# A change to a kernel

A Trainium2 kernel in Tile for eight cores. Each change is traced through the code before it is run; then its result is given, and at the end why.

## The inputs

From the reference program:

~~~python
D_MODEL = 2048
BATCH = 1
SEQ = 1024
DEPTH = 1
D_MIX = D_MODEL
D_BRANCH = D_MIX // 4
RWKV_HEAD = 64
RWKV_HEADS = D_BRANCH // RWKV_HEAD
RWKV_LORA_W = 64
RWKV_LORA_A = 64
RWKV_GN_EPS = 64e-5
ATT_HEAD = 64
ATT_Q_HEADS = D_BRANCH // ATT_HEAD
ATT_KV_HEADS = 2
ATT_GROUP = ATT_Q_HEADS // ATT_KV_HEADS
WINDOW = 128
ATT_BLOCK = WINDOW
NEG_INF = -1e30
POOL_WINDOWS = (2, 4, 8, 16)
POOL_GROUPS = len(POOL_WINDOWS)
POOL_CH = D_BRANCH // POOL_GROUPS
SGU_CHUNK = 128
SGU_GROUPS = 4
SGU_CH = D_BRANCH // SGU_GROUPS
LN_EPS = 1e-5
NORM_EPS = 1e-6
A_COLS = 3 * D_BRANCH + RWKV_LORA_W + RWKV_LORA_A
B_COLS = D_BRANCH + 2 * ATT_KV_HEADS * ATT_HEAD
C_COLS = D_BRANCH
D_COLS = 2 * D_BRANCH
G_COLS = D_MIX
D_IN = A_COLS + B_COLS + C_COLS + D_COLS + G_COLS
SPLITS = (A_COLS, A_COLS + B_COLS, A_COLS + B_COLS + C_COLS, A_COLS + B_COLS + C_COLS + D_COLS)
kernel_name = 'hybrid_parallel_rwkv7_swa_pool_sgu'
_first_inputs = setup_float32
~~~

The reference program's inputs, by name, type and shape, before any split over the cores:

~~~text
x: bfloat16 [1, 1024, 2048]
pre_norm_w: bfloat16 [1, 2048]
post_norm_w: bfloat16 [1, 2048]
w_in: bfloat16 [1, 2048, 6016]
shift_mu: bfloat16 [1, 1664]
rwkv_w0: bfloat16 [1, 512]
rwkv_w_up: bfloat16 [1, 64, 512]
rwkv_a0: bfloat16 [1, 512]
rwkv_a_up: bfloat16 [1, 64, 512]
rwkv_k_k: bfloat16 [1, 512]
rwkv_k_a: bfloat16 [1, 512]
rwkv_r_k: bfloat16 [1, 8, 64]
rwkv_ln_w: bfloat16 [1, 512]
rwkv_ln_b: bfloat16 [1, 512]
attn_sinks: bfloat16 [1, 8]
pool_w: bfloat16 [1, 4, 128, 128]
pool_scale: bfloat16 [1, 512]
sgu_norm_w: bfloat16 [1, 512]
sgu_w: bfloat16 [1, 4, 128, 128]
sgu_b: bfloat16 [1, 4, 128]
w_out: bfloat16 [1, 2048, 2048]
~~~

## The kernel

This version passes the check below. Parts that the changes do not touch are left out, as marked.

~~~python
import numpy as np
import ml_dtypes
import concourse.bass as bass
from concourse import mybir
from concourse.replica_groups import get_dma_mask_from_physical, logical_to_physical_core_id
BF = mybir.dt.bfloat16
F32 = mybir.dt.float32
I32 = mybir.dt.int32
OP = mybir.AluOpType
AF = mybir.ActivationFunctionType
AX = mybir.AxisListType
MUL, ADD, SUB, MAX = OP.mult, OP.add, OP.subtract, OP.max
GROUPS = [list(range(8))]
H = slice(64, 128)
LO = slice(0, 64)
T = 1024
ORDERED = {mybir.EngineType.PE, mybir.EngineType.Pool, mybir.EngineType.SP, mybir.EngineType.DVE, mybir.EngineType.Activation}
CW = float(np.exp(-0.5))
class Clock:
    LAT = 0.1
    def __init__(self):
        self.t = {k: 0.0 for k in "TVAP"}
        self.wr, self.touch, self.table = {}, {}, "exp"
    def reset(self, **t):
        self.t.update(t)
        self.wr.clear()
        self.touch.clear()
    @staticmethod
    def where(ap):
        es = mybir.dt.size(ap.dtype) if hasattr(mybir.dt, "size") else (4 if ap.dtype in (F32, I32) else 2)
        dims = list(ap.ap)
        try:
            st, n = int(dims[0][0]), int(dims[0][1])
            off = int(ap.offset)
            p0, c0 = off // st, off % st
            c1 = c0 + sum((int(m) - 1) * int(q) for q, m in dims[1:]) + 1
            return ap.tensor.name, (p0, p0 + n, c0 * es, c1 * es)
        except (TypeError, ValueError):
            return ap.tensor.name, (0, 128, 0, 1 << 30)
    def ready(self, ap):
        name, (a, b, c, d) = self.where(ap[:] if not isinstance(ap, bass.AP) else ap)
        return max([e for (p, q, r, s_, e) in self.wr.get(name, ()) if p < b and a < q and r < d and c < s_], default=0.0) + self.LAT
    def wrote(self, ap, end):
        name, reg = self.where(ap)
        lst = self.wr.setdefault(name, [])
        lst.append(reg + (end,))
        del lst[:-96]
    def note(self, key, op, a, k):
# ... lines 49 to 58 left out
        elif key == "A":
            cost = n / 1.2 + 0.07
            f = str(k.get("func", ""))
            tab = "gelu" if "elu" in f else "exp" if ("Exp" in f or "Tanh" in f) else self.table
            if tab != self.table:
# ... lines 64 to 78 left out
        live = [[g, None] for g in gens]
# ... lines 80 to 96 left out
    def __init__(self, eng, key, clk):
        self._e, self._k, self._c = eng, key, clk
    def __getattr__(self, op):
        f = getattr(self._e, op)
        def call(*a, **k):
            r = f(*a, **k)
            self._c.note(self._k, op, a, k)
            return r
        return call
def input_shard_spec():
    g4 = ("core_a", "core_b")
    return {
        "w_out": (None, None, "hbm"),
        "post_norm_w": (None, "hbm"),
        "pool_w": (None, g4, None, None),
        "sgu_w": (None, g4, None, None),
        "sgu_b": (None, g4, None),
    }
def _consts():
    s = np.arange(128)[:, None]
    t = np.arange(128)[None, :]
    cols = [(s == t)]
    for l in range(7):
        b = 1 << l
        cols.append((s // (2 * b) == t // (2 * b)) & ((s // b) % 2 == 0) & ((t // b) % 2 == 1))
    cols[1:] = [-c.astype(np.float32) for c in cols[1:]]
    cols += [(s <= t), -(s < t).astype(np.float32), (s <= t)]
    return np.concatenate([np.asarray(c, np.float32) for c in cols], axis=1).astype(ml_dtypes.bfloat16)
def _core_table():
    tab = np.zeros((8, 128, 32), np.float32)
    for c in range(8):
        w = 2 << (c // 2)
        tab[c, :, 0] = 1.0 / w
        tab[c, :, 1:17] = w / np.minimum(np.arange(16) + 1, w)
        tab[c, :, 17 + 2 * (c // 2)] = 1.0
        tab[c, :, 18 + 2 * (c // 2)] = 1.0
    return tab
def _bias_table():
    qi = np.arange(128)[:, None]
    sj = np.arange(256)[None, :]
    dist = qi + 128 - sj
    ok = (dist >= 0) & (dist < 128)
    tab = np.zeros((8, 128, 3, 256), ml_dtypes.bfloat16)
    for h in range(8):
        slope = np.float32(2.0 ** (-8.0 * (h + 1) / 8))
        b = np.where(ok, -8 * slope * dist.astype(np.float32), np.float32(-1e30))
        b0 = np.where(ok & (sj >= 128), b, np.float32(-1e30))
        tab[h, :, 0], tab[h, :, 1], tab[h, :, 2] = b0, b, b
    return tab.reshape(8, 128, 768)
def kernel(tc, ins, outs):
    nc = tc.nc
    clk = Clock()
    V, S, P, PE = Eng(nc.vector, "V", clk), Eng(nc.scalar, "A", clk), Eng(nc.gpsimd, "P", clk), Eng(nc.tensor, "T", clk)
    SY = nc.sync
    out = outs[0]
    act = S.activation
    ctab_d = nc.inline_tensor(_core_table(), name="core_tab")
    btab_d = nc.inline_tensor(_bias_table(), name="bias_tab")
# ... lines 155 to 159 left out
    with tc.manual_schedule(engines=ORDERED), pool_ctx as pool, wk_ctx as wk, mm_ctx as pmm, pk_ctx as pwk, \
            nc.allow_non_contiguous_dma(reason="column slices"), nc.allow_low_precision(reason="bf16"):
        def tl(shape, dt=BF, name=None):
            return pool.tile(shape, dt, name=name)
        def wt(shape, dt, tag):
            return wk.tile(shape, dt, name=tag, tag=tag)
        def ps(shape=(128, 512), dt=F32):
            return pwk.tile(list(shape), dt, name="wkp", tag="wkp")
        flags, free, cfg = {}, {}, {"slack": 1.2}
        banks = [pmm.tile([128, 512], F32, name=f"mm{i}") for i in range(4)]
        def on(*aps):
            return lambda: max((clk.ready(a) for a in aps), default=0.0)
        def eng(keys, *aps, slack=None):
            return lambda: max([clk.t[k] - (cfg["slack"] if slack is None else slack) for k in keys] + [clk.ready(a) for a in aps])
        def flag(*names):
            return lambda: max(flags.get(n, 1e8) for n in names)
        def both(*cs):
            return lambda: max(c() for c in cs)
        def mark(name, dt=0.0):
            print('MARK',name,{k:round(v,1) for k,v in clk.t.items()})
            flags[name] = max(clk.t.values()) + dt if dt else 0.0
        def take():
            yield lambda: min(free.values(), default=1e8)
            i = min(free, key=free.get)
            del free[i]
            return i
        def give(i):
            free[i] = clk.touch.get(banks[i][:].tensor.name, 0.0) + clk.LAT
        def bfv(i):
            return banks[i][:].bitcast(BF)
# ... lines 190 to 203 left out
        warm = tl([128, 1], F32, "warm")
        act(out=warm[:], in_=magic[:, 0:1], func=AF.Tanh)
        def wload(dst, col, n):
            SY.dma_start(out=dst, in_=w_in[:, :, bass.ds(pid * 64 + col, n)])
# ... lines 208 to 217 left out
        def hold(dst, src):
            V.tensor_copy(out=dst, in_=src)
        NP = 12
# ... lines 221 to 233 left out
            def pload(col, ap, rows):
                SY.dma_start(out=par_b[rows, col:col + ap.shape[1]], in_=ap)
            def vec(name):
                return ins[name][0, bass.ds(pid * 64, 64)].unsqueeze(1)
# ... lines 238 to 248 left out
        def small_loads_2():
            SY.dma_start(out=par_c[H, 0:1], in_=ins["rwkv_ln_b"][0, bass.ds(pid * 64, 64)].unsqueeze(1))
            SY.dma_start(out=par_c[H, 1:2], in_=ins["sgu_norm_w"][0, bass.ds(pid * 64, 64)].unsqueeze(1))
            SY.dma_start(out=rk2[H, 0:1], in_=ins["rwkv_r_k"][0, bass.ds(pid, 1), :].rearrange("o n -> n o"))
            SY.dma_start(out=cns[:, 128:1408], in_=cns_d[:, 128:1408])
# ... lines 254 to 262 left out
        def param_math():
            V.tensor_copy(out=wup[LO, 1, 0:64], in_=wup[LO, 0, 64:128])
            V.tensor_copy(out=aup[H, 1, 0:64], in_=aup[H, 0, 64:128])
            V.tensor_copy(out=par[:], in_=par_b[:])
            V.tensor_copy(out=par[LO, 0:3], in_=par_b[H, 0:3])
            V.tensor_copy(out=par[LO, 4:8], in_=par_b[H, 4:8])
            V.tensor_scalar(out=hp[:, 0:2], in0=par[:, 4:6], scalar1=0.5, scalar2=None, op0=MUL)
            V.tensor_scalar(out=hp[:, 2:3], in0=par[:, 7:8], scalar1=0.5, scalar2=None, op0=MUL)
            V.tensor_scalar(out=hp[:, 3:4], in0=par[:, 7:8], scalar1=-0.5, scalar2=1.0, op0=MUL, op1=ADD)
            V.tensor_scalar(out=hp[:, 4:8], in0=par[:, 0:4], scalar1=-1.0, scalar2=1.0, op0=MUL, op1=ADD)
        def rsqrt(dst, v, n, tag):
            a = wt([128, n], F32, "rsq_a" + tag)
            V.tensor_scalar(out=a[:].bitcast(I32), in0=v.bitcast(I32), scalar1=1, scalar2=None,
                            op0=OP.arith_shift_right)
            V.tensor_tensor(out=dst.bitcast(I32), in0=magic[:, 0:n], in1=a[:].bitcast(I32), op=SUB)
            for _ in range(2):
                yield eng("V", dst)
                V.tensor_tensor(out=a[:], in0=dst, in1=dst, op=MUL)
                V.scalar_tensor_tensor(out=a[:], in0=a[:], scalar=-0.5, in1=v, op0=MUL, op1=MUL)
                V.scalar_tensor_tensor(out=dst, in0=a[:], scalar=1.5, in1=dst, op0=ADD, op1=MUL)
        def rsqrt1(dst, v):
            a = wt([128, 2], F32, "rsq_1")
            V.tensor_scalar(out=a[:, 0:1].bitcast(I32), in0=v.bitcast(I32), scalar1=1, scalar2=None, op0=OP.arith_shift_right)
            V.tensor_tensor(out=dst.bitcast(I32), in0=magic[:, 0:1], in1=a[:, 0:1].bitcast(I32), op=SUB)
            V.tensor_scalar(out=a[:, 1:2], in0=v, scalar1=-0.5, scalar2=None, op0=MUL)
            for _ in range(2):
                V.tensor_scalar(out=a[:, 0:1], in0=dst, scalar1=a[:, 1:2], scalar2=dst, op0=MUL, op1=MUL)
                V.tensor_scalar(out=dst, in0=a[:, 0:1], scalar1=1.5, scalar2=dst, op0=ADD, op1=MUL)
# ... lines 291 to 306 left out
        junk = arena[:, 4096:5120]
        act(out=junk[:], in_=x_own[:, 0:1024], func=AF.Square, accum_out=ssq[:, 0:1])
        junk2 = arena[:, 5120:6144]
        V.scalar_tensor_tensor(out=junk2[:], in0=x_own[:, 1024:2048], scalar=1.0, in1=x_own[:, 1024:2048],
                               op0=MUL, op1=MUL, accum_out=ssq[:, 1:2])
        ms = tl([128, 1], F32, "ms")
        V.tensor_scalar(out=ms[:], in0=ssq[:, 0:1], scalar1=ssq[:, 1:2], scalar2=2048e-6, op0=ADD, op1=ADD)
# ... lines 314 to 319 left out
        V.tensor_scalar(out=prew[:], in0=prew_b[:], scalar1=float(np.sqrt(2048.0)), scalar2=None, op0=MUL)
        for i in range(4):
# ... lines 322 to 327 left out
            else:
                for a in range(4):
                    act(out=hT[i][:, a, :], in_=pt[:, a, :], func=AF.Copy, scale=prew[:, 4 * i + a:4 * i + a + 1])
        junk_ps = ps()
        for _ in range(9):
            PE.matmul(junk_ps[:], lhsT=ident, rhs=xs[:, 0:512], start=True, stop=True)
        shared = [hq[:], loT[:], kAll[:], vAll[:]] + [st_rx[:]] + [t[:] for t in ba_rx + cd_rx + os_rx]
        with tc.collective(replica_groups=GROUPS, shared_outs=shared, sems=24) as cc:
            sem = list(cc.sems)
            def bcast(dst, src, s, **kw):
                inc = cc.remote_dma_broadcast_einops(dst, src, remote_sem=s, **kw)
                return inc
# ... lines 340 to 345 left out
            def lora():
                plo = ps((128, 128))
                for k in range(16):
                    PE.matmul(plo[:], lhsT=wlo[:, k, :], rhs=hT[k // 4][:, k % 4, :], start=k == 0, stop=k == 15)
                lo_s = tl([128, 128], BF, "lo_s")
                S.copy(out=lo_s[:], in_=plo[:])
                loV = loT[:, 2:2 + T].rearrange("p (r f) -> p r f", r=8)
                i1 = bcast(loV, lo_s[:], sem[4], repeat="R p f -> S p R f")
                cc.wait_inc(sem[4], i1, acquire=[loV])
                hold(wkv[0:1, 0, 0:1], lo_s[0:1, 0:1])
            AR = tl([128, 2, 4, 2, 128], BF, "AR")
# ... lines 357 to 366 left out
            TM = tl([128, 8 * 192 + 64], BF, "TM")
            P.memset(TM[:, 1536:1600], 0.0)
            MT = tl([128, 8 * 64 + 64], BF, "MT")
# ... lines 370 to 372 left out
            QS = tl([128, 1024], BF, "QS")
# ... lines 374 to 380 left out
            def hrhs(k, p):
                return hq[:, 4 * p:4 * p + 4, k // 4, k % 4, :]
            def mmk(acc, w, k, p):
                PE.matmul(acc[:].rearrange("q (b t) -> q b t", b=4), lhsT=w[:, k, :], rhs=hrhs(k, p),
                          start=k == 0, stop=k == 15)
            par_rows = {0: H, 1: LO}
            z1 = tl([128, 3, 512], BF, "z1")
            def evac_z(i, p, src, eng):
                rows = src[1]
                for dst, sc in ((z1[par_rows[p], i, :], hp[rows, 4 + i:5 + i]), (mz[par_rows[p], i, 1:513], par[rows, i:i + 1])):
                    if eng is S:
                        act(out=dst, in_=src[0], func=AF.Copy, scale=sc)
                    else:
                        V.tensor_scalar(out=dst, in0=src[0], scalar1=sc, scalar2=None, op0=MUL)
            a_rk, a_qv = banks[0:2], banks[2:4]
            def first(ws, q):
                for a_, w_, p_ in ws:
                    for k in range(4 * q, 4 * q + 4):
                        mmk(a_, w_, k, p_)
            f_rk = [(a_rk[p], wg["rk"], p) for p in range(2)]
            f_qv = [(a_qv[p], wg["qv"], p) for p in range(2)]
            def own_kv():
# ... lines 403 to 407 left out
                for g in range(2):
                    S.copy(out=k_s[:, 4 * g:4 * g + 4, :], in_=pk_[64 * g:64 * g + 64, :].unsqueeze(1).to_broadcast([64, 4, 128]))
                pv_ = ps((128, 128))
                for k in range(16):
# ... lines 412 to 451 left out
            def composite():
# ... lines 453 to 455 left out
                for i in range(2):
# ... lines 457 to 462 left out
                    for a in range(0, 8, 4):
                        yield eng("A", pt)
                        S.copy(out=wcT[:, 8 * i + a:8 * i + a + 4, :], in_=pt[:, a:a + 4, :])
                    give(bk)
                for i in range(2):
# ... lines 468 to 472 left out
                    yield eng("A", pt)
                    S.copy(out=wg["cu"][:, 8 * i:8 * i + 8, 0:64], in_=pt[:])
                    give(bk)
                mark("comp")
            def out_params():
                V.tensor_copy(out=rk2[LO, 1:2], in_=rk2[H, 0:1])
                V.tensor_scalar(out=par[:, 8:10], in0=par_c[:], scalar1=0.5, scalar2=None, op0=MUL)
                V.tensor_scalar(out=lnw_b[:], in0=lnw_b[:], scalar1=0.5, scalar2=None, op0=MUL)
            def sgu_setup():
                yield both(flag("AM"), eng("V"))
                V.tensor_scalar(out=sgb[H], in0=sgb[H], scalar1=0.5, scalar2=None, op0=MUL)
                swT = tl([128, 128], BF, "swT")
                bk = yield from take()
                pt = bfv(bk)[:, 0:128]
                PE.transpose(out=pt, in_=swr[:], identity=ident)
                yield eng("V", pt)
                V.tensor_tensor(out=swT[:], in0=pt, in1=cns[:, 8 * 128:9 * 128], op=MUL)
                give(bk)
                rk["swT"] = swT
                mark("swT")
            def lora_shift():
                tlo = arena[:, 0:1024]
                d1 = arena[:, 1024:2048]
                V.tensor_scalar(out=tlo[:], in0=loT[:, 2:2 + T], scalar1=hp[:, 7:8], scalar2=None, op0=MUL)
                V.tensor_scalar(out=d1[:], in0=loT[:, 1:1 + T], scalar1=par[:, 3:4], scalar2=None, op0=MUL)
                V.tensor_tensor(out=tlo[:], in0=tlo[:], in1=d1[:], op=ADD)
                act(out=tlo[LO], in_=tlo[LO], func=AF.Tanh)
                return tlo
            ba_src = [tl([128, 4, 2, 128], BF, f"ba_src{p}") for p in range(2)]
# ... lines 502 to 504 left out
            def gate(name, p):
# ... lines 506 to 511 left out
                th = rmask[:].bitcast(BF)[:, 512 * p:512 * p + 512]
                act(out=th[:], in_=a[:], func=AF.Tanh, scale=0.5)
                s = tl([128, 512], BF, f"sg{name}{p}")
                S.copy(out=s[:], in_=a[:])
                give(bk)
                if (name, p) == ("cd", 0):
                    yield eng("V", s[:])
                    V.scalar_tensor_tensor(out=s[:], in0=th[:], scalar=1.0, in1=s[:], op0=ADD, op1=MUL)
                else:
                    act(out=th[:], in_=th[:], func=AF.Copy, bias=1.0)
                    yield eng("P", s[:])
                    P.tensor_tensor(out=s[:], in0=th[:], in1=s[:], op=MUL)
                sg[name, p] = s
                mark(("sg", name, p))
            def c4(ap):
                return ap.rearrange("p (c t) -> p c t", c=4)
            def dup(src):
                V.tensor_copy(out=src[:, :, 1, :], in_=src[:, :, 0, :])
            def rwkv_pre(tlo):
# ... lines 531 to 533 left out
                tw = arena[:, 5632:6656].bitcast(F32)
                act(out=tw[:], in_=px[:], func=AF.Tanh, scale=0.5, bias=hp[:, 0:1])
                px = ps()
                for p in range(2):
                    PE.matmul(px[:], lhsT=aup[:, p, :], rhs=tlo[:, 512 * p:512 * p + 512], start=p == 0, stop=p == 1)
                ta = wt([128, 512], BF, "ta")
                act(out=ta[:], in_=px[:], func=AF.Tanh, scale=0.5, bias=hp[:, 1:2])
                V.tensor_scalar(out=tw[:], in0=tw[:], scalar1=-0.5 * CW, scalar2=-0.5 * CW, op0=MUL, op1=ADD)
                L = arena[:, 3584:4608].bitcast(F32)
# ... lines 543 to 547 left out
            def rwkv_exp(ta, tw, L, Lc):
                E, Ei, Em = [arena[:, 2048 + 512 * n:2560 + 512 * n] for n in range(3)]
                act(out=Em[:], in_=tw[:], func=AF.Exp)
                act(out=Ei[:], in_=Lc[:], func=AF.Exp, scale=-1.0)
                act(out=E[:], in_=Lc[:], func=AF.Exp)
                D1 = wt([64, 8], F32, "D1")
                F = wt([64, 8], F32, "F")
                for p in range(2):
                    act(out=D1[:, 4 * p:4 * p + 4], in_=c4(L[par_rows[p]])[:, :, 63], func=AF.Exp)
                    act(out=F[:, 4 * p:4 * p + 4], in_=c4(Lc[par_rows[p]])[:, :, 127], func=AF.Exp)
                return ta, E, Ei, Em, F, D1
            zrows = ((0, a_rk, LO), (1, a_rk, H), (2, a_qv, H))
            def rwkv_z(w_):
                i, a_, rows = zrows[w_]
                for p in range(2):
                    evac_z(i, p, (a_[p][rows], rows), V if i == 1 and p else S)
            def rwkv_zadd(i):
                V.tensor_copy(out=mz[LO, i, 0:1], in_=mz[H, i, 512:513])
                V.tensor_tensor(out=z1[:, i, :], in0=z1[:, i, :], in1=mz[:, i, 0:512], op=ADD)
            def ev_q():
                for p in range(2):
                    S.copy(out=qz[p][LO], in_=a_qv[p][LO])
            def rwkv(pre):
                ta, E, Ei, Em, F, D1 = pre
# ... lines 572 to 574 left out
                SQ = wt([128, 512], BF, "SQ")
                act(out=SQ[:], in_=kk, func=AF.Square, scale=par[:, 6:7])
                ga = arena[:, 7168:7680]
                V.tensor_scalar(out=ga[:], in0=ta[:], scalar1=0.5, scalar2=0.5, op0=MUL, op1=ADD)
# ... lines 579 to 590 left out
                RK = wt([128, 512], BF, "RK")
# ... lines 592 to 602 left out
                NT = wt([128, 8, 128], BF, "NT")
                AM = wt([128, 8, 384], BF, "AM")
                rk.update(Bt=Bt, Kt=Kt, AM=AM)
                for c in range(8):
# ... lines 607 to 610 left out
                    PE.matmul(pa[:, 256:512], lhsT=Kt[:, cc_], rhs=ar, start=True, stop=True)
                    act(out=NT[:, c, :], in_=pa[:, 0:128], func=AF.Copy, scale=rss[:, c:c + 1])
                    V.tensor_tensor(out=AM[:, c, :], in0=pa[:, 128:512], in1=cns[:, 1024:1408], op=MUL)
                    yield eng("V", slack=0.8)
                    if c == 5:
                        mark("scores")
                def mask(l):
                    return cns[:, 128 * (l + 1):128 * (l + 2)].unsqueeze(1).to_broadcast([128, 8, 128])
                Yf, NL = {}, {}
                def prep(l):
                    if l > 6:
                        return
                    if l:
                        Yf[l] = wk.tile([128, 8, 128], BF, name="Yf", tag="Yf", bufs=3)
                        P.memset(Yf[l][:].rearrange("p c t -> p (c t)").rearrange("p (n h b) -> p n h b", h=2, b=1 << l)[:, :, 1, :], 0.0)
                    NL[l] = wk.tile([128, 8, 128], BF, name="NL", tag="NL", bufs=3)
                    (V if l < 2 else P).tensor_tensor(out=NL[l][:], in0=NT[:], in1=mask(l), op=MUL)
                for l in range(2):
                    prep(l)
                X = wt([128, 8, 128], BF, "X")
                XT = wt([128, 8, 128], BF, "XT")
# ... lines 632 to 639 left out
                for p in range(2):
# ... lines 641 to 647 left out
                    else:
                        S.copy(out=X[:, 4 * p:4 * p + 4, :], in_=py[:])
                prep(2)
                for l in range(1, 7):
                    b = 1 << l
                    def cols(ap, h):
                        return ap.rearrange("p (n h b) -> p n h b", h=2, b=b)[:, :, h, :]
                    def cols4(t, p, h):
                        return cols(t[:, 4 * p:4 * p + 4, :].rearrange("p c t -> p (c t)"), h)
                    def half_bank(t, o):
                        return t[:, o:o + 256].rearrange("p (n b) -> p n b", b=b)
                    def pcols(t, o, c):
                        return t[:, o + 64 * c:o + 64 * c + 64].rearrange("p (n b) -> p n b", b=b)
                    py = [ps(), ps()]
                    for p in range(2):
# ... lines 663 to 667 left out
                        else:
                            S.copy(out=cols4(Yf[l], p, 0), in_=half_bank(py[p], 0))
                    prep(l + 2)
                    for p in range(2):
                        yield on(Yf[l][:, 4 * p:4 * p + 4, :], XT[:, 4 * p:4 * p + 4, :])
                        if l < 6:
# ... lines 674 to 681 left out
                            else:
                                S.copy(out=cols4(X, p, 0), in_=half_bank(py[p], 256))
                        pxt = ps()
                        for c in range(4):
                            g = 4 * p + c
                            if p and l < 4:
                                PE.matmul(pcols(pxt, 0, c), lhsT=ident, rhs=cols(XT[:, g, :], 1), start=True, stop=False)
                            PE.matmul(pcols(pxt, 0, c), lhsT=Yf[l][:, g, :], rhs=cols(XT[:, g, :], 1), start=not p or l >= 4, stop=True)
                        if p and l < 4:
                            S.copy(out=cols4(XT, p, 1), in_=half_bank(pxt, 0))
                        else:
                            V.tensor_tensor(out=cols4(XT, p, 1), in0=half_bank(pxt, 0), in1=cols4(XT, p, 1), op=ADD)
                W = wt([128, 8, 128], BF, "W")
                GF = wt([128, 8, 64], BF, "GF")
# ... lines 696 to 702 left out
                    for c in range(4):
                        PE.matmul(pw[:, c, :], lhsT=XT[:, 4 * p + c, :], rhs=WR[:, 4 * p + c, :], start=True, stop=True)
                    V.tensor_tensor(out=W[:, q, :], in0=pw[:], in1=rss[:, q].unsqueeze(2).to_broadcast([128, 4, 128]), op=MUL)
                for p in range(2):
                    q = slice(4 * p, 4 * p + 4)
                    yield on(W[:, q, :])
                    pmg = ps((128, 4, 128))
                    for c in range(4):
                        g = 4 * p + c
                        o = g * 192
                        PE.matmul(pmg[:, c, 0:64], lhsT=W[:, g, :], rhs=tmx[:, g, 0:64], start=True, stop=True)
                        PE.matmul(pmg[:, c, 64:128], lhsT=TM[:, o:o + 128], rhs=W[:, g, 64:128], start=True, stop=False)
                        PE.matmul(pmg[:, c, 64:128], lhsT=TM[:, o + 64:o + 192], rhs=tmx[:, g, 128:192], start=False, stop=True)
                    V.tensor_tensor(out=MT[LO, 256 * p:256 * p + 256].rearrange("p (c n) -> p c n", c=4), in0=pmg[LO, :, 0:64],
                                    in1=ident[LO, 0:64].unsqueeze(1).to_broadcast([64, 4, 64]), op=ADD)
                    S.copy(out=GF[LO, q, :], in_=pmg[LO, :, 64:128])
                    pq = ps()
                    for c in range(4):
                        PE.matmul(pq[:, 128 * c:128 * c + 128], lhsT=W[:, 4 * p + c, :], rhs=AM[:, 4 * p + c, 0:128], start=True, stop=True)
                    V.tensor_tensor(out=c4(QS[LO, 512 * p:512 * p + 512]), in0=c4(pq[LO]), in1=AR[par_rows[p], p, :, 1, :], op=ADD)
                rk["W"] = W
                cfg["slack"] = 0.25
                for c in range(7):
                    yield on(S_all[:, c, :], MT[LO, 256 * (c // 4):256 * (c // 4) + 256])
                    pst = ps((128, 64))
                    PE.matmul(pst[:], lhsT=ident, rhs=GF[:, c, :], start=True, stop=False)
                    PE.matmul(pst[:], lhsT=MT[:, 64 * c:64 * c + 128], rhs=S_all[:, c, :], start=False, stop=True)
                    act(out=S_all[LO, c + 1, :], in_=pst[LO], func=AF.Copy, scale=F[:, c:c + 1])
                    if c == 2:
                        mark(("S", 0))
                mark(("S", 1))
                cfg["slack"] = 0.8
            rk = {}
            def tokmajor():
                yield flag("AM", "z2")
                Bt, Kt, AM, bon = rk["Bt"], rk["Kt"], rk["AM"], rk["bon"]
                vv = z1[:, 2, :]
                WR = rk["WR"] = wt([128, 8, 128], BF, "WR")
                TMv = TM[:, 0:1536].rearrange("q (p c n) -> q p c n", p=2, c=4)
                tmx = rk["tmx"] = TM[:, 0:1536].rearrange("q (c n) -> q c n", c=8)
                half = {0: slice(64, 128), 1: slice(0, 64)}
                b3 = yield from take()
                pt3 = bfv(b3)[:, 0:512].rearrange("p (c t) -> p c t", c=4)
                for c in range(4):
                    PE.transpose(out=pt3[:, c, :], in_=vv[:, 128 * c:128 * c + 128], identity=ident)
                yield eng("A", pt3)
                for p in range(2):
                    S.copy(out=TMv[:, p, :, 128:192], in_=pt3[:, :, half[p]])
                give(b3)
                b4 = yield from take()
                yield on(TMv[:, :, :, 128:192])
                pav = banks[b4][:].rearrange("p (c n) -> p c n", c=8)
                for c in range(8):
                    PE.matmul(pav[:, c, :], lhsT=AM[:, c, 128:256], rhs=tmx[:, c, 128:192], start=True, stop=True)
                yield eng("A", pav)
                S.copy(out=WR[:, :, 64:128], in_=pav[:])
                give(b4)
                b1 = yield from take()
                pt1 = bfv(b1).rearrange("p (i c t) -> p i c t", i=2, c=4)
                for i, t_ in enumerate((Bt, Kt)):
                    for c in range(4):
                        PE.transpose(out=pt1[:, i, c, :], in_=t_[:, 128 * c:128 * c + 128], identity=ident)
                    yield None
                for p in range(2):
                    yield eng("A", pt1)
                    for i in range(2):
                        S.copy(out=TMv[:, p, :, 64 * i:64 * i + 64], in_=pt1[:, i, :, half[p]])
                give(b1)
                b2 = yield from take()
                pt2 = bfv(b2).rearrange("p (c t) -> p c t", c=8)
                for c in range(8):
                    PE.transpose(out=pt2[:, c, :], in_=AR[:, c // 4, c % 4, 0, :], identity=ident)
                for p in range(2):
                    yield eng("A", pt2)
                    act(out=WR[:, 4 * p:4 * p + 4, 0:64], in_=pt2[:, 4 * p:4 * p + 4, half[p]], func=AF.Copy, scale=-1.0)
                give(b2)
                mark("tok")
                bonv = rk["bonv"] = wt([128, 8, 64], BF, "bonv")
                P.tensor_tensor(out=bonv[:], in0=tmx[:, :, 128:192], in1=bon[:].unsqueeze(2).to_broadcast([128, 8, 64]), op=MUL)
            def rwkv_out(p):
                yield flag("tok", ("S", p))
                W, AM, tmx, bonv = rk["W"], rk["AM"], rk["tmx"], rk["bonv"]
                yield on(S_all[:, 4 * p + 3, :])
                pyy = ps((128, 4, 64))
                for c in range(4):
                    g = 4 * p + c
                    PE.matmul(pyy[:, c, :], lhsT=AM[:, g, 0:128], rhs=W[:, g, 64:128], start=True, stop=False)
                    PE.matmul(pyy[:, c, :], lhsT=AM[:, g, 256:384], rhs=tmx[:, g, 128:192], start=False, stop=False)
                    PE.matmul(pyy[:, c, :], lhsT=QS[:, 128 * g:128 * g + 128], rhs=S_all[:, g, :], start=False, stop=True)
                yv = wt([128, 4, 64], F32, f"yv{p}")
                act(out=yv[:], in_=pyy[:], func=AF.Copy, scale=64.0)
                ysq = wt([128, 4, 64], F32, f"ysq{p}")
                st = wt([128, 3, 4], F32, f"gst{p}")
                act(out=ysq[:], in_=pyy[:], func=AF.Square, scale=8.0)
                V.tensor_reduce(out=st[:, 0, :], in_=pyy[:], axis=AX.X, op=ADD)
                yield eng("V", ysq[:])
                V.tensor_tensor(out=st[:, 2, :], in0=st[:, 0, :], in1=st[:, 0, :], op=MUL)
                V.tensor_reduce(out=st[:, 1, :], in_=ysq[:], axis=AX.X, op=ADD)
                yield eng("V")
                V.tensor_tensor(out=st[:, 1, :], in0=st[:, 1, :], in1=st[:, 2, :], op=SUB)
                V.tensor_scalar(out=st[:, 1, :], in0=st[:, 1, :], scalar1=0.0, scalar2=4096 * 64e-5, op0=MAX, op1=ADD)
                rs = wt([128, 4], F32, f"grs{p}")
                yield from rsqrt(rs[:], st[:, 1, :], 4, str(p))
                ynt = wt([128, 4, 64], BF, f"ynt{p}")
                V.scalar_tensor_tensor(out=st[:, 0, :], in0=st[:, 0, :], scalar=-1.0, in1=rs[:], op0=MUL, op1=MUL)
                yield eng("A", st[:])
                for c in range(4):
                    act(out=ynt[:, c, :], in_=yv[:, c, :], func=AF.Identity, scale=rs[:, c:c + 1], bias=st[:, 0, c:c + 1])
                yield eng("V", ynt[:])
                V.tensor_tensor(out=ynt[:], in0=ynt[:], in1=lnw_b[:].unsqueeze(1).to_broadcast([128, 4, 64]), op=MUL)
                V.tensor_tensor(out=yab[p][:, :, 64:128], in0=ynt[:], in1=bonv[:, 4 * p:4 * p + 4, :], op=ADD)
                yield flag(("att", p), ("sg", "ba", p))
                yield lambda: clk.ready(yab[p][:]) + 1.5
                pyt = ps((128, 512), BF)[:]
                for c in range(4):
                    PE.transpose(out=pyt[:, 128 * c:128 * c + 128], in_=yab[p][:, c, :], identity=ident)
                V.scalar_tensor_tensor(out=ba_src[p][:, :, 0, :], in0=c4(pyt), scalar=par[:, 8:9], in1=c4(sg["ba", p][:]), op0=ADD, op1=MUL)
                dup(ba_src[p])
                a2a("ba", p, 11 + p)
                mark(("barx", p), 2.5 if p else 4.0)
            def ba_out(p):
                yield flag(("barx", p), ("att", 0), ("att", 1), "comp", "swT")
                if p:
                    yield flag(("sg", "cd", 1), ("cdrx", 1))
                yield from outp("ba", p)
            def last(p):
                yield from fin(p)
            def attn(p):
                yield lambda: 5.8
                m = wt([128, 4], F32, f"att_m{p}")
                bks = []
                for i in range(2):
                    bk = yield from take()
                    bks.append(bk)
                    pp = banks[bk][:].rearrange("p (j n) -> p j n", j=2)
                    bb = btab[:, 0:2, :] if (p == 0 and i == 0) else btab[:, 1:3, :]
                    for j in range(2):
                        b = 4 * p + 2 * i + j
                        q = qz[p][:, 128 * (2 * i + j):128 * (2 * i + j) + 128]
                        PE.matmul(pp[:, j, :], lhsT=ident, rhs=bb[:, j, :], start=True, stop=False)
                        if b == 0:
                            PE.matmul(pp[:, j, 0:128], lhsT=q, rhs=kAll[:, 0, :], start=False, stop=False)
                            PE.matmul(pp[:, j, 128:256], lhsT=q, rhs=kAll[:, 0, :], start=False, stop=True)
                        else:
                            PE.matmul(pp[:, j, :].rearrange("p (a t) -> p a t", a=2), lhsT=q, rhs=kAll[:, b - 1:b + 1, :], start=False, stop=True)
                    yield eng("V", pp)
                    V.tensor_reduce(out=m[:, 2 * i:2 * i + 2], in_=pp[:], axis=AX.X, op=MAX)
                nm = wt([128, 4], F32, f"att_nm{p}")
                if p == 0:
                    V.tensor_copy(out=sink[:], in_=sk_b[:])
                    V.tensor_scalar(out=nsink[:], in0=sk_b[:], scalar1=-1.0, scalar2=None, op0=MUL)
                V.tensor_scalar(out=nm[:], in0=m[:], scalar1=-0.125, scalar2=nsink[:], op0=MUL, op1=OP.min)
                sm = wt([128, 4], F32, f"att_sm{p}")
                pe_ = arena[:, 1024 * p:1024 * p + 1024].rearrange("q (b n) -> q b n", b=4)
                for b in range(4):
                    yield eng("A", nm[:])
                    act(out=pe_[:, b, :], in_=banks[bks[b // 2]][:, 256 * (b % 2):256 * (b % 2) + 256], func=AF.Exp, scale=0.125, bias=nm[:, b:b + 1], accum_out=sm[:, b:b + 1])
                    if b % 2:
                        give(bks[b // 2])
                es = wt([128, 4], F32, f"att_es{p}")
                act(out=es[:], in_=nm[:], func=AF.Exp, bias=sink[:])
                mark(("exp", p))
                if p:
                    yield flag(("att", 0))
                bk = yield from take()
                ptp = bfv(bk).rearrange("p (b t) -> p b t", b=8)
                yield on(pe_[:])
                for b in range(4):
                    for j in range(2):
                        PE.transpose(out=ptp[:, 2 * b + j, :], in_=pe_[:, b, 128 * j:128 * j + 128], identity=ident)
                pT = arena[:, 2048:3072].rearrange("q (b n) -> q b n", b=8)
                for h in range(2):
                    yield eng("A", ptp)
                    S.copy(out=pT[:, 4 * h:4 * h + 4, :], in_=ptp[:, 4 * h:4 * h + 4, :])
                give(bk)
                yield eng("V", es[:])
                V.tensor_tensor(out=sm[:], in0=sm[:], in1=es[:], op=ADD)
                V.reciprocal(out=sm[:], in_=sm[:])
                V.tensor_scalar(out=sm[:], in0=sm[:], scalar1=0.5, scalar2=None, op0=MUL)
                bk = yield from take()
                po = banks[bk][:, 0:256].rearrange("p (b n) -> p b n", b=4)
                yield on(pT[:])
                for b in range(4):
                    g = 4 * p + b
                    o = po[:, b, :]
                    if g == 0:
                        PE.matmul(o, lhsT=pT[:, 1, :], rhs=vAll[:, 0:64], start=True, stop=True)
                    else:
                        PE.matmul(o, lhsT=pT[:, 2 * b, :], rhs=vAll[:, 64 * (g - 1):64 * g], start=True, stop=False)
                        PE.matmul(o, lhsT=pT[:, 2 * b + 1, :], rhs=vAll[:, 64 * g:64 * g + 64], start=False, stop=True)
                yield eng("V", po)
                V.tensor_tensor(out=yab[p][:, :, 0:64], in0=po[:], in1=sm[:].unsqueeze(2).to_broadcast([128, 4, 64]), op=MUL)
                give(bk)
                mark(("att", p))
            def dv_proj():
                for g in range(8):
                    for k in range(16):
                        PE.matmul(banks[0][:, 64 * g:64 * g + 64], lhsT=hq[:, g, k // 4, k % 4, :], rhs=wdv[:, k, :], start=k == 0, stop=k == 15)
            def stage_ev():
                yield eng("A")
                S.copy(out=qz[0][LO], in_=a_qv[0][LO])
                give(2)
                yield eng("A")
                S.copy(out=qz[1][LO], in_=a_qv[1][LO])
                give(3)
                yield eng("V")
                rwkv_zadd(2)
                mark("z2")
                yield eng("A")
                S.copy(out=gvb[:], in_=banks[0][:].rearrange("p (g n) -> p g n", g=8))
                give(0)
            def stage_st():
                yield flag(("exp", 0), ("exp", 1))
                yield eng("A")
                act(out=gvb[:], in_=gvb[:], func=AF.Gelu)
                q = wdv[:].rearrange("p a n -> p (a n)").bitcast(F32).rearrange("p (g n) -> p g n", g=8)
                act(out=q[:], in_=gvb[:], func=AF.Square)
                st = tl([128, 16], F32, "dst")
                yield eng("V", gvb[:])
                V.tensor_reduce(out=st[:, 0:8], in_=gvb[:], axis=AX.X, op=ADD)
                yield eng("V", q)
                V.tensor_reduce(out=st[:, 8:16], in_=q, axis=AX.X, op=ADD)
                inc = bcast(st_rx[:], st[:], sem[7], repeat="R p f -> S p R f")
                cc.wait_inc(sem[7], inc, acquire=[st_rx[:]])
                mark("st", 3.0)
                yield flag(("att", 0), ("att", 1))
                late_loads()
                yield flag("st")
                yield eng("V")
                ds = wt([128, 16], F32, "dsum")
                V.tensor_reduce(out=ds[:], in_=st_rx[:].rearrange("p r k -> p k r"), axis=AX.X, op=ADD)
                P.tensor_scalar(out=ds[:], in0=ds[:], scalar1=1.0 / 512, scalar2=None, op0=MUL)
                mq = wt([128, 8], F32, "dmq")
                P.tensor_tensor(out=mq[:], in0=ds[:, 0:8], in1=ds[:, 0:8], op=MUL)
                P.tensor_tensor(out=mq[:], in0=ds[:, 8:16], in1=mq[:], op=SUB)
                P.tensor_scalar(out=mq[:], in0=mq[:], scalar1=0.0, scalar2=1e-5, op0=MAX, op1=ADD)
                rs = wt([128, 8], F32, "drs")
                a_ = wt([128, 16], F32, "rsq_d")
                yield on(mq[:])
                V.tensor_scalar(out=a_[:, 0:8].bitcast(I32), in0=mq[:].bitcast(I32), scalar1=1, scalar2=None, op0=OP.arith_shift_right)
                V.tensor_tensor(out=rs[:].bitcast(I32), in0=magic[:], in1=a_[:, 0:8].bitcast(I32), op=SUB)
                P.tensor_scalar(out=a_[:, 8:16], in0=mq[:], scalar1=-0.5, scalar2=None, op0=MUL)
                for _ in range(2):
                    P.tensor_tensor(out=a_[:, 0:8], in0=rs[:], in1=rs[:], op=MUL)
                    P.tensor_tensor(out=a_[:, 0:8], in0=a_[:, 0:8], in1=a_[:, 8:16], op=MUL)
                    P.tensor_scalar(out=a_[:, 0:8], in0=a_[:, 0:8], scalar1=1.5, scalar2=None, op0=ADD)
                    P.tensor_tensor(out=rs[:], in0=rs[:], in1=a_[:, 0:8], op=MUL)
                yield eng("V", rs[:])
                V.tensor_tensor(out=gvb[:], in0=gvb[:], in1=ds[:, 0:8].unsqueeze(2).to_broadcast([128, 8, 64]), op=SUB)
                yield eng("V")
                V.tensor_tensor(out=vn[:, 64:576].rearrange("p (g n) -> p g n", g=8), in0=gvb[:], in1=rs[:].unsqueeze(2).to_broadcast([128, 8, 64]), op=MUL)
                mark("vn")
            def cu(p):
                yield flag(("exp", 0), ("exp", 1), "comp")
                bk = yield from take()
                a = banks[bk]
                for k in range(16):
                    mmk(a, wg["cu"], k, p)
                    yield None
                gu = wt([128, 512], BF, f"gu{p}")
                yield eng("A", a[:])
                act(out=gu[H], in_=a[H], func=AF.Gelu)
                ca = wt([64, 512], F32, "ca")
                S.copy(out=ca[:], in_=a[LO])
                give(bk)
                cur = slice(16 + 512 * p, 16 + 512 * p + 512)
                if p:
                    yield flag("scan")
                yield eng("V")
                V.tensor_tensor_scan(out=cs[:, cur], data0=ones_b[:], data1=ca[:], initial=cs[:, 15 + 512 * p:16 + 512 * p], op0=MUL, op1=ADD)
                mark("scan")
                yield eng("V")
                d = wt([64, 512], F32, "pd")
                lag = cs[:, bass.ds((16 + 512 * p) - (2 << (pidV // 2)), 512)]
                V.tensor_tensor(out=d[:], in0=cs[:, cur], in1=lag, op=SUB)
                if p == 0:
                    V.tensor_tensor(out=d[:, 0:16], in0=d[:, 0:16], in1=ctab[LO, 1:17], op=MUL)
                yield eng("V")
                V.scalar_tensor_tensor(out=gu[LO], in0=d[:], scalar=ctab[LO, 0:1], in1=ca[:], op0=MUL, op1=SUB)
                cures[p] = gu
                mark(("cu", p))
            def stage_cd():
                for p in range(2):
                    yield flag(("sg", "cd", p), "vn", ("cu", p), "swT")
                    yield from dfin(p, cures[p], rk["swT"])
                    a2a("cd", p, 9 + p)
                    mark(("cdrx", p), 2.5 if p else 4.0)
            def cd_out(p):
                yield flag(("cdrx", p), ("att", 0), ("att", 1), ("sg", "ba", p), "tok", "comp", "swT")
                yield from outp("cd", p)
            def stage_gate(p):
                if p:
                    yield flag(("att", 1))
                for n_ in ("cd", "ba"):
                    yield from gate(n_, p)
            def dfin(p, gu, swT):
                P.tensor_tensor(out=cd_src[p][:, :, 0, :], in0=c4(gu[:]), in1=c4(sg["cd", p][:]), op=MUL)
                yield lambda: clk.ready(vn[:]) + 1.0
                pd = ps()
                for b in range(4):
                    PE.matmul(pd[:, 128 * b:128 * b + 128], lhsT=vn[:, 256 * p + 64 * b:256 * p + 64 * b + 128], rhs=swT[:], start=True, stop=True)
                yield eng("V", pd[:])
                yd = wt([128, 512], BF, "jk")
                V.scalar_tensor_tensor(out=c4(yd[H]), in0=c4(pd[H]), scalar=par[H, 9:10],
                                       in1=sgb[H].unsqueeze(1).to_broadcast([64, 4, 128]), op0=MUL, op1=ADD)
                yield eng("V", cd_src[p][:, :, 0, :])
                V.tensor_tensor(out=cd_src[p][H, :, 0, :], in0=c4(yd[H]), in1=cd_src[p][H, :, 0, :], op=MUL)
                dup(cd_src[p])
            def a2a(nm, p, s):
                src = (ba_src if nm == "ba" else cd_src)[p]
                dst = (ba_rx if nm == "ba" else cd_rx)[p]
                inc = bcast(dst[:], src[:].rearrange("p j d t -> p (j d) t"), sem[s], rearrange="R p S f -> S p R f")
                cc.wait_inc(sem[s], inc, acquire=[dst[:]])
            po2, n_po = {}, {}
            def outp(nm, p):
                rx_ = (ba_rx if nm == "ba" else cd_rx)[p]
                if p in po2:
                    yield flag(("po", p))
                else:
                    po2[p], n_po[p] = [], [0, 0]
                    for h in range(2):
                        po2[p].append(banks[(yield from take())])
                    mark(("po", p))
                for h in range(2):
                    for r in range(8):
                        n_po[p][h] += 1
                        PE.matmul(po2[p][h][:], lhsT=rx_[:, r, :], rhs=wo[nm][:, r, 512 * h:512 * h + 512],
                                  start=n_po[p][h] == 1, stop=n_po[p][h] == 16)
                        if n_po[p][h] == 16:
                            mark(("po2", p, h))
                        yield None
            def fin(p):
                os_ = wt([128, 2], F32, f"os{p}")
                zp = wg["cd" if p else "qv"][:].rearrange("p a n -> p (a n)")[:, 1024:2048]
                if p:
                    yield flag("o0")
                for h in range(2):
                    yield flag(("po2", p, h))
                    yield on(po2[p][h][:])
                    jk = wt([128, 512], BF, "jk")
                    act(out=jk[:], in_=po2[p][h][:], func=AF.Square, accum_out=os_[:, h:h + 1])
                    V.tensor_tensor(out=zp[:, 512 * h:512 * h + 512], in0=po2[p][h][:], in1=postw[:, 512 * h:512 * h + 512], op=MUL)
                inc = bcast(os_rx[p][:], os_[:], sem[13 + p], repeat="R p f -> S p R f")
                cc.wait_inc(sem[13 + p], inc, acquire=[os_rx[p][:]])
                mark(("os", p), 3.0)
                if p:
                    store(0, [slice(512, 768), slice(768, 1024)], True)
                act(out=sq1[:], in_=eps6[:], func=AF.Sqrt)
                yield flag(("os", p))
                yield eng("V")
                t = wt([128, 8, 2], F32, "ost")
                V.tensor_tensor(out=t[:], in0=os_rx[p][:], in1=ctab[:, 17:25].unsqueeze(2).to_broadcast([128, 8, 2]), op=MUL)
                v = wt([128, 1], F32, "osv")
                V.tensor_reduce(out=v[:], in_=t[:].rearrange("p r k -> p (r k)"), axis=AX.X, op=ADD)
                r = wt([128, 1], F32, "osr")
                act(out=r[:], in_=v[:], func=AF.Sqrt, scale=1.0 / 2048, bias=eps6[:])
                V.reciprocal(out=r[:], in_=r[:])
                if p == 0:
                    yield flag(("barx", 1))
                cols = [slice(256 * i, 256 * i + 256) for i in range(4)]
                for c_ in cols:
                    V.scalar_tensor_tensor(out=o_rx[p][:, 0, c_], in0=zp[:, c_], scalar=r[:], in1=xres[p][:, c_], op0=MUL, op1=ADD)
                sems_ = sem[19:23] if p else sem[15:19]
                for arm in tc.SwitchCoreId([mybir.EngineType.Pool], n=128):
                    rank = arm.logical % 8
                    phys = [logical_to_physical_core_id(arm.logical - rank + i, 0) for i in range(8)]
                    masks = [get_dma_mask_from_physical(phys[i], phys[0]) for i in range(8)]
                    for c_, s_ in zip(cols, sems_):
                        if rank == 0:
                            cc.wait_inc(s_, sum(m_.bit_count() for m_ in masks[1:]), acquire=[o_rx[p][:, 1:8, c_]])
                        else:
                            cc.remote_dma(o_rx[p][:, rank, c_], o_rx[p][:, 0, c_], remote_sem=s_, pid=phys[0] % 8,
                                          routing_id=arm.pa.rid, dma_engine_mask=masks[rank])
                if p:
                    store(1, cols, False)
                else:
                    store(0, cols[:2], False)
                    mark("o0")
            def store(p, cols, held):
                if held:
                    S.copy(out=o_rx[p][0:1, 0, cols[0].start:cols[0].start + 1], in_=o_rx[p][0:1, 0, cols[0].start:cols[0].start + 1])
                for c_ in cols:
                    with tc.If(pid == 0):
                        for h in range(2):
                            dst = out[0, 512 * p:512 * p + 512, :].rearrange("(j t) (h n) -> t j h n", t=128, h=2)[:, :, h, c_]
                            SY.dma_start(out=dst, in_=o_rx[p][:, :, c_].rearrange("t (j h) n -> t j h n", h=2)[:, :, h])
            wo = {}
            def wo_load(nm, lo, hi):
                wo[nm] = arena[:, (0 if nm == "ba" else 8192):(8192 if nm == "ba" else 16384)].rearrange("p (r n) -> p r n", r=8)
                for hs, base in ((LO, lo), (H, hi)):
                    SY.dma_start(out=wo[nm][hs], in_=ins["w_out"][0, base:base + 512, :].rearrange("(r p) n -> p r n", p=64))
            postw, xres = None, None
            def late_loads():
                nonlocal postw, xres
                postw = wg["qv"][:].rearrange("p a n -> p (a n)")[:, 0:1024]
                SY.dma_start(out=postw[:], in_=ins["post_norm_w"][0].partition_broadcast(128))
                xres = []
                for p in range(2):
                    t = wg["rk"][:].rearrange("p a n -> p (a n)")[:, 1024 * p:1024 * p + 1024]
                    SY.dma_start(out=t[:], in_=ins["x"][0, bass.ds((pid // 2) * 128 + 512 * p, 128),
                                                       bass.ds((pid % 2) * 1024, 1024)])
                    xres.append(t)
                wo_load("ba", 512, 0)
            def drain(g):
                while True:
                    try:
                        next(g)
                    except StopIteration as e:
                        return e.value
            tlo = lora_shift()
            rwkv_z(1)
            pre = rwkv_pre(tlo)
            rwkv_z(0)
            first(f_qv[1:], 3)
            pre = rwkv_exp(*pre)
            rwkv_zadd(1)
            rwkv_zadd(0)
            rw = rwkv(pre)
            next(rw)
            own_kv()
            rwkv_z(2)
            dv_proj()
            gvb = wt([128, 8, 64], F32, "gvb")
            clk.reset(T=0.0, V=1.9, A=2.0, P=1.5)
            free.update({1: 3.3})
            cures = {}
            clk.run([rw, rwkv_out(0), rwkv_out(1), composite(), stage_ev(), sgu_setup(), attn(0), attn(1), stage_st(), tokmajor(), cu(0), cu(1),
                     stage_cd(), stage_gate(0), stage_gate(1), last(0), last(1), ba_out(0), cd_out(0), ba_out(1), cd_out(1)])
~~~

## The check

Each version is built for the chip and then run in the instruction-level simulator with its race detector on. The run must end, and the outputs must be finite and agree with the reference within bounds. A version can fail by a data race, a semaphore race, a deadlock, NaN or inf, wrong values, a read of memory that it has not written, or a refusal by the build. The simulator fills memory that was never written with NaN and refuses most reads of bytes that still belong to an earlier tile. Tile gives a tile its slot at its first write; tiles of one tag take their slots in the order in which the code first writes them, while other ready work may be reordered; a deadlock over slots is found when the kernel is built.

## Change 1, to the kernel above

~~~diff
--- before.py
+++ after.py
@@ -855,7 +855,7 @@
                 sm = wt([128, 4], F32, f"att_sm{p}")
                 pe_ = arena[:, 1024 * p:1024 * p + 1024].rearrange("q (b n) -> q b n", b=4)
                 for b in range(4):
-                    yield eng("A", nm[:])
+                    yield eng("A", nm[:], slack=0.4)
                     act(out=pe_[:, b, :], in_=banks[bks[b // 2]][:, 256 * (b % 2):256 * (b % 2) + 256], func=AF.Exp, scale=0.125, bias=nm[:, b:b + 1], accum_out=sm[:, b:b + 1])
                     if b % 2:
                         give(bks[b // 2])
@@ -872,8 +872,12 @@
                         PE.transpose(out=ptp[:, 2 * b + j, :], in_=pe_[:, b, 128 * j:128 * j + 128], identity=ident)
                 pT = arena[:, 2048:3072].rearrange("q (b n) -> q b n", b=8)
                 for h in range(2):
-                    yield eng("A", ptp)
-                    S.copy(out=pT[:, 4 * h:4 * h + 4, :], in_=ptp[:, 4 * h:4 * h + 4, :])
+                    if p and h:
+                        yield eng("V", ptp)
+                        V.tensor_copy(out=pT[:, 4 * h:4 * h + 4, :], in_=ptp[:, 4 * h:4 * h + 4, :])
+                    else:
+                        yield eng("A", ptp)
+                        S.copy(out=pT[:, 4 * h:4 * h + 4, :], in_=ptp[:, 4 * h:4 * h + 4, :])
                 give(bk)
                 yield eng("V", es[:])
                 V.tensor_tensor(out=sm[:], in0=sm[:], in1=es[:], op=ADD)
@@ -916,7 +920,7 @@
                 yield eng("A")
                 act(out=gvb[:], in_=gvb[:], func=AF.Gelu)
                 q = wdv[:].rearrange("p a n -> p (a n)").bitcast(F32).rearrange("p (g n) -> p g n", g=8)
-                act(out=q[:], in_=gvb[:], func=AF.Square)
+                P.tensor_tensor(out=q[:], in0=gvb[:], in1=gvb[:], op=MUL)
                 st = tl([128, 16], F32, "dst")
                 yield eng("V", gvb[:])
                 V.tensor_reduce(out=st[:, 0:8], in_=gvb[:], axis=AX.X, op=ADD)
@@ -962,7 +966,7 @@
                 gu = wt([128, 512], BF, f"gu{p}")
                 yield eng("A", a[:])
                 act(out=gu[H], in_=a[H], func=AF.Gelu)
-                ca = wt([64, 512], F32, "ca")
+                ca = wt([64, 512], F32, f"ca{p}")
                 S.copy(out=ca[:], in_=a[LO])
                 give(bk)
                 cur = slice(16 + 512 * p, 16 + 512 * p + 512)
@@ -972,7 +976,7 @@
                 V.tensor_tensor_scan(out=cs[:, cur], data0=ones_b[:], data1=ca[:], initial=cs[:, 15 + 512 * p:16 + 512 * p], op0=MUL, op1=ADD)
                 mark("scan")
                 yield eng("V")
-                d = wt([64, 512], F32, "pd")
+                d = wt([64, 512], F32, f"pd{p}")
                 lag = cs[:, bass.ds((16 + 512 * p) - (2 << (pidV // 2)), 512)]
                 V.tensor_tensor(out=d[:], in0=cs[:, cur], in1=lag, op=SUB)
                 if p == 0:
~~~

### Trace

1. The hunks in order.
   - (a) `attn`: `eng("A", nm[:])` gains `slack=0.4` ahead of the four Exp activations. It touches only the build-time clock condition.
   - (b) `attn`: for p=1, h=1 the copy of `ptp[:, 4:8, :]` into `pT[:, 4:8, :]` moves from `S` to `V`. It touches one `banks` bank and `arena[:, 2560:3072]`.
   - (c) `stage_st`: the Square of `gvb` into `q` (a float32 view of `wdv`) moves from `act` to `P.tensor_tensor`.
   - (d) `cu`: the tag `ca` becomes `ca0`/`ca1`, shape [64, 512] F32.
   - (e) `cu`: the tag `pd` becomes `pd0`/`pd1`, same shape.

2. Hunk (a): does `eng` accept the keyword, and can the wait stay unmet? The definition is `def eng(keys, *aps, slack=None)`, and `rwkv` already calls `eng("V", slack=0.8)`. The value becomes `max(clk.t["A"] - 0.4, clk.ready(nm))`. Default slack is 1.2, then 0.25 or 0.8 after `cfg["slack"]` is set. The result is a finite time and not a flag, so it cannot stay at 1e8. Its effect is to move the Exp instructions in the traced order, usually later. `run` is left out, so the exact interleaving is not derived here.

3. Does a later Exp break an ordering that rests on time? `mark(("exp", p))` follows the four Exps, and `stage_st` and `cu` wait on `flag(("exp", 0), ("exp", 1))`. The Gelu on `gvb` must follow the `S.copy(out=gvb[:], ...)` in `stage_ev`, which has no flag in common with it. Delaying the `exp` marks pushes the Gelu later relative to that copy, which is the harmless direction. The pools are also involved: `give(bks[b // 2])` comes after b=1 and b=3, so at most two banks per attention half are held. With attn(0) holding two, its gives depend only on `nm` and time and never on another taker, so no cycle over `free` arises from the added delay.

4. Arena under (a) and (b). `pe_` occupies `arena[:, 0:1024]` for p=0 and `[:, 1024:2048]` for p=1, and `pT` occupies `[:, 2048:3072]` for both. For p=1, `if p: yield flag(("att", 0))` comes before the transposes. `mark(("att", 0))` follows the p=0 matmuls that read `pT`, so p=1 overwrites are traced after those reads, and Tile adds the write-after-read wait, now from V to PE. `wo_load("ba", ...)`, which covers `[:, 0:8192]`, is called in `late_loads` after `flag(("att", 0), ("att", 1))`, so it follows the new V write as well as its readers.

5. Hunk (b), PSUM: `ptp = bfv(bk)` viewed as 8 × 128 bf16 is 2048 bytes, exactly one bank. For p=1, ACT reads bytes 0:1024 and V reads 1024:2048 of the same bank on the same partitions. Can these collide? The Trainium skill's PSUM page counts ScalarE and VectorE reads of the same bank and quadrant as a collision even at disjoint columns. Both reads are of one Tile tensor, and Tile serializes a same-bank pair from two engines within a tensor. The kernel has an equal shape in `rwkv`: `act(out=NT..., in_=pa[:, 0:128])` next to `V.tensor_tensor(..., in0=pa[:, 128:512])`. The pair is ordered, at some cost in time.

6. Operands of (b): a bf16 PSUM read, and a bf16 SBUF write of 4 × 128 elements on V. The same PSUM page permits VectorE reads of any dtype at element alignment, and the start at element 512 is aligned. The two loop trips for p=1 write `pT[:, 0:4, :]` through S and `pT[:, 4:8, :]` through V, so all eight blocks exist before `yield on(pT[:])` and the `po` matmuls. For p=0 both trips still take the `else` arm. `give(bk)` runs after both, so the next taker's matmuls are traced after both reads, and the bank's dependency covers both engines.

7. Hunk (c), legality and values: `gvb` is [128, 8, 64] F32 in SBUF. `q` is `wdv` rearranged, bitcast to F32, and split with g=8, so `wdv` holds 16 × 64 bf16 = 2048 bytes = 512 floats, matching 8 × 64. GpSimd sees no PSUM here. The kernel already runs float32 `P.tensor_tensor(..., op=MUL)` for `mq`. The product `gvb*gvb` is the Square.

8. Hunk (c), order: is `gvb` complete and `wdv` dead? The Gelu is the preceding traced instruction on ACT, so Pool waits for it through a cross-engine dependency. `wdv` was last read by `dv_proj` matmuls, traced before `clk.run`, giving Pool a write-after-read wait on PE. The readers are `V.tensor_reduce(out=st[:, 8:16], in_=q, ...)`, a V after Pool read, and later the `gvb` subtraction, a V write after the Pool read. Each crosses engines in traced order, and Tile inserts the wait. `yield eng("V", q)` uses `clk.ready(q)`; the `P` wrapper calls `note` as it does for other Pool ops. `note` is partly left out.

9. Can Pool's new position close a cycle through the collectives? The Square precedes `inc = bcast(st_rx[:], st[:], sem[7], ...)` in trace order, and that broadcast already needs `st`, hence `q`. So the added edge points from earlier to later, and every core traces the same order. `sem[7]` still has one broadcast and one `wait_inc` with `inc`, so no semaphore count changes.

10. Hunk (d): `ca{p}` is written by `S.copy(out=ca[:], in_=a[LO])` and read by the scan (`data1=ca[:]`) and by the final `in1=ca[:]`, all through the local name in the same generator. Earlier, one tag served both p; now each p has its own slot, so a slot wait is removed. Did that wait order anything else? The running sum through `cs` is ordered by `if p: yield flag("scan")`, and the data dependency on `cs[:, 527:528]` is tracked as its own tensor.

11. Hunk (e): `pd{p}` is written whole by the subtraction before its reads: `d[:, 0:16]` for p=0, then the `scalar_tensor_tensor`. `lag` starts at 16-2=14 down to 16-16=0 for p=0, inside `cs` and unchanged. The removed slot reuse orders nothing but the tile itself.

12. Space: each new tag costs 512 × 4 = 2048 bytes per partition per slot, and the two added tags come to 4096 bytes at one slot each. The default of `wk_ctx` and many allocations stand in left-out lines, so the total cannot be formed. The arena and weight-tile reuse suggests a crowded SBUF, so a refusal stays possible.

13. Weighing: no printed line yields an untracked access, an unwritten read or a changed count. The riskiest new access is the V read of the second half of `ptp` beside ACT's read; it closes by Tile's same-bank serialization within one tensor, with `give(bk)` after both. The remaining risks are 4 KiB of extra SBUF and a shifted trace order over the rotating `wkp` slots. The forecast is a pass.

Verdict before the run: it passes the check (chance of passing: 77 in 100).

### Result

The version passed the check.

## Why change 1 passed

A near version deadlocked:

~~~text
concourse.bass_interp.DeadlockException: Deadlock detected!
Tile ca_1383 (needed by I-1384, InstTensorCopy from kernel.py::102) is waiting for a slot of tag 'ca' (without tag= or offset=, a tile's tag is its name) of pool 'wrk' (bufs=1); all of that tag's slots are held by ca_1326.
If the tiles on a line above must be live at the same time, raise bufs= for their tag or give some of them another tag.
Core 0, ins I-1390, InstActivation from kernel.py::102 deadlocked waiting for instruction I-1384, InstTensorCopy from kernel.py::102 to start in instruction I-1390
[cut]
~~~

From that version to this one:

~~~diff
--- before.py
+++ after.py
@@ -967,5 +967,5 @@
                 yield eng("A", a[:])
                 act(out=gu[H], in_=a[H], func=AF.Gelu)
-                ca = wt([64, 512], F32, "ca")
+                ca = wt([64, 512], F32, f"ca{p}")
                 S.copy(out=ca[:], in_=a[LO])
                 give(bk)
@@ -977,5 +977,5 @@
                 mark("scan")
                 yield eng("V")
-                d = wt([64, 512], F32, "pd")
+                d = wt([64, 512], F32, f"pd{p}")
                 lag = cs[:, bass.ds((16 + 512 * p) - (2 << (pidV // 2)), 512)]
                 V.tensor_tensor(out=d[:], in0=cs[:, cur], in1=lag, op=SUB)
~~~

The place most likely to break is the `ca` tile in `cu`. `cu(1)` runs `S.copy(out=ca[:], in_=a[LO])` before `if p: yield flag("scan")`, and `cu(0)` reads its own `ca` a last time only in the `scalar_tensor_tensor` after `mark("scan")`. No flag keeps the second copy behind that read.

With one tag and `bufs=1`, the near version's copy I-1384 waited for the slot held by `ca_1326`, and activation I-1390 waited behind it on the in-order ACT queue. Likely the Vector read that frees `ca_1326` stood behind a Vector instruction needing an ACT result traced after I-1384; the message is cut before that side. Both waits are in the message: the slot still held by `ca_1326`, and I-1390 waiting for I-1384 to start. That ACT takes its instructions in order here comes from `tc.manual_schedule(engines=ORDERED)`, with `mybir.EngineType.Activation` in `ORDERED`.

`ca = wt([64, 512], F32, f"ca{p}")` gives each half its own slot, so I-1384's wait has no counterpart and the edge is gone. The repair also splits `pd`, which the printed part of the message does not name. The kernel before the change used one `ca` tag and passed, likely because its traced order put `cu(0)`'s last read early enough; `run` is left out, so this is not shown. The near version built no program, so nothing reached a chip.

The trace in hindsight. The forecast was right. Step 10 decided it: it saw that "a slot wait is removed" with the new tag. It asked only what that wait might have ordered and never saw that the wait could itself deadlock ACT, so the tag change was treated as tidying when it is what keeps the other edits buildable. Step 13 names only the rotating `wkp` slots and no single-slot tag that two generators share.

Steps 2 and 8 leaned on the partly left-out `run` and `note`, and step 12 on an unseen pool total. The pass settles the space doubt and the doubt over a shifted trace order for this build; the ACT and Vector reads of one bank on a chip rest on Tile's same-bank rule.

To carry over. When edits shift the traced order of interleaved generators under a manual schedule, check each `bufs=1` tag shared by two of them: if one writes its tile on an in-order engine before any flag that follows the other's last read, the slot wait can close a cycle.
